# A change to a kernel

A Trainium2 kernel in Tile. Each change is traced through the code before it is run; then its result is given, and at the end why.

## The inputs

From the reference program:

~~~python
D_MODEL = 1024
BATCH = 1
SEQ = 2048
DEPTH = 1
DEC_BATCH = 8
DEC_SEQ = 16
PAST_LEN = 128
CHUNK = 64
GDN_HEADS = 4
GDN_HEAD_DIM = 128
GDN_WIDTH = GDN_HEADS * GDN_HEAD_DIM
SC_WIDTH = D_MODEL - GDN_WIDTH
GDN_CONV = 4
SC_CONV = 3
D_FF = -(-8 * D_MODEL // (3 * 256)) * 256
EPS = 1e-6
OFF_QKV = 3 * GDN_WIDTH
OFF_Z = OFF_QKV + GDN_WIDTH
OFF_B = OFF_Z + GDN_HEADS
OFF_A = OFF_B + GDN_HEADS
OFF_SB = OFF_A + SC_WIDTH
OFF_SC = OFF_SB + SC_WIDTH
IN_DIM = OFF_SC + SC_WIDTH
kernel_name = 'hybrid_gdn_shortconv_stream_step'
_drawn_inputs = setup_inputs
def setup_inputs(seed: int = 0) -> dict:
    key = jax.random.key(seed)
    ks = jax.random.split(key, 24)
    f32 = jnp.float32
    def nrm(k, shape, scale):
        return jax.random.normal(k, shape, f32) * scale
    def gain(k, shape):
        return 1.0 + 0.02 * jax.random.normal(k, shape, f32)
    dt = jnp.exp(jax.random.uniform(ks[9], (DEPTH, GDN_HEADS), f32, np.log(1e-3), np.log(1e-1)))
    return {
        'x_prompt': nrm(ks[0], (BATCH, SEQ, D_MODEL), 1.0),
        'x_sample': nrm(ks[1], (DEC_BATCH, DEC_SEQ, D_MODEL), 1.0),
        'cache_gdn_conv': nrm(ks[2], (DEPTH, DEC_BATCH, GDN_CONV - 1, 3 * GDN_WIDTH), 1.0),
        'state_gdn': nrm(ks[3], (DEPTH, DEC_BATCH, GDN_HEADS, GDN_HEAD_DIM, GDN_HEAD_DIM), 0.05),
        'cache_sc_conv': nrm(ks[4], (DEPTH, DEC_BATCH, SC_CONV - 1, SC_WIDTH), 1.0),
        'norm_mix_pre': gain(ks[5], (DEPTH, D_MODEL)),
        'w_in': nrm(ks[6], (DEPTH, D_MODEL, IN_DIM), D_MODEL ** -0.5),
        'conv_qkv_w': nrm(ks[7], (DEPTH, GDN_CONV, 3 * GDN_WIDTH), GDN_CONV ** -0.5),
        'a_log': jnp.log(jax.random.uniform(ks[8], (DEPTH, GDN_HEADS), f32, 1.0, 16.0)),
        'dt_bias': dt + jnp.log(-jnp.expm1(-dt)),
        'gdn_norm_w': gain(ks[10], (DEPTH, GDN_HEAD_DIM)),
        'conv_sc_w': nrm(ks[11], (DEPTH, SC_CONV, SC_WIDTH), SC_CONV ** -0.5),
        'w_o': nrm(ks[12], (DEPTH, D_MODEL, D_MODEL), D_MODEL ** -0.5),
        'norm_mix_post': gain(ks[13], (DEPTH, D_MODEL)),
        'norm_ffn_pre': gain(ks[14], (DEPTH, D_MODEL)),
        'w_gate': nrm(ks[15], (DEPTH, D_MODEL, D_FF), D_MODEL ** -0.5),
        'w_up': nrm(ks[16], (DEPTH, D_MODEL, D_FF), D_MODEL ** -0.5),
        'w_down': nrm(ks[17], (DEPTH, D_FF, D_MODEL), D_FF ** -0.5),
        'norm_ffn_post': gain(ks[18], (DEPTH, D_MODEL)),
    }
def setup_inputs(seed=0):
    import zlib
    import numpy as np
    out = dict(_drawn_inputs(seed))
    spreads = {}
    factors = {'gdn_norm_w': 5.744, 'norm_mix_post': 3.327, 'norm_ffn_pre': 3.429, 'norm_ffn_post': 5.037}
    for name, (base, spread) in spreads.items():
        noise = np.random.default_rng([zlib.crc32(name.encode()), seed]).standard_normal(out[name].shape)
        drawn = base * np.exp(spread * noise) if base else spread * noise
        out[name] = __import__('jax').numpy.asarray(drawn.astype(out[name].dtype))
    for name, factor in factors.items():
        out[name] = (out[name] * factor).astype(out[name].dtype)
    return out
~~~

## The kernel

This version passes the check below. Parts that the changes do not touch are left out, as marked.

~~~python
from contextlib import ExitStack
import numpy as np
import concourse.bass as bass
import concourse.tile as tile
from concourse import mybir
from concourse._compat import with_exitstack
F32 = mybir.dt.float32
F32R = mybir.dt.float32r
BF16 = mybir.dt.bfloat16
AF = mybir.ActivationFunctionType
ALU = mybir.AluOpType
PSUM = bass.MemoryType.PSUM
DRAM = bass.MemoryType.DRAM
P = 128
D = 1024
KD = D // P
# ... lines 17 to 23 left out
EPS = 1e-6
NEG = -1.0e30
GROUPS = [[0, 1, 2, 3], [4, 5, 6, 7], [8, 9, 10], [11, 12, 16], [13, 14, 15]]
PLACE = {t: (gi, i) for gi, g in enumerate(GROUPS) for i, t in enumerate(g)}
MAXT = max(len(g) for g in GROUPS)
# ... lines 29 to 49 left out
NDR = 4
# ... lines 51 to 67 left out
    same = (i[:, None] // LS) == (i[None, :] // LS)
# ... lines 69 to 100 left out
):
    nc = tc.nc
    V, A, G, T = nc.vector, nc.scalar, nc.gpsimd, nc.tensor
# ... lines 104 to 113 left out
    x2d = [dram.tile([P, D], F32, name=f"x2d{t}") for t in range(NT)]
# ... lines 115 to 125 left out
    def rstd(small, ss, n, scale, eps, tag):
        m = small.tile([P, n], F32, tag=tag[0] + "m", name=tag + "m")
        V.tensor_scalar(out=m, in0=ss, scalar1=scale, scalar2=eps, op0=ALU.mult, op1=ALU.add)
        r = small.tile([P, n], F32, tag=tag + "r", name=tag + "r")
        G.tensor_tensor(out=r, in0=m, in1=neghalf[:, :n], op=ALU.pow)
        return r
# ... lines 132 to 137 left out
    with ExitStack() as ph:
# ... lines 139 to 142 left out
        small = ph.enter_context(tc.tile_pool(name="small", bufs=2))
# ... lines 144 to 174 left out
        G.memset(ones_r.bitcast(F32), 1.0)
# ... lines 176 to 203 left out
        def x_rows_load(tiles, i, nx):
            if not i:
                nx["ss"] = small.tile([P, 2 * MAXT], F32, tag="xss", name="xss")
# ... lines 207 to 213 left out
        def x_rows(i, nx):
            for q, xt in enumerate(nx["xt"]):
                acc = nx["ss"][:, q * MAXT + i:q * MAXT + i + 1]
                with tc.issue_after(mark["A"].ins):
                    A.activation(xt, xt, AF.Square, accum_out=acc)
        def x_factors(tiles, nx):
            n = len(tiles)
            ss = nx["ss"]
            V.tensor_add(ss[:, :n], ss[:, :n], ss[:, MAXT:MAXT + n])
            nx["rg"] = diagonal(rstd(small, ss[:, :n], n, 1.0 / D, EPS, "x"), n)
# ... lines 224 to 240 left out
        def weights(j, gi):
# ... lines 242 to 244 left out
            if not (gi <= late or (gi == RAWG and j % 2)):
                wloads.append(nc.sync.dma_start(out=w2.bitcast(F32), in_=wsplit[j]))
                while stores:
                    stores.pop()()
# ... lines 249 to 251 left out
            for q in range(parts):
# ... lines 253 to 255 left out
                mark["rest"] = V.tensor_tensor(out=wl[:, c], in0=wr[:, c], in1=wh[:, c].bitcast(F32), op=ALU.subtract)
            wloads.append(wload)
            while stores and len(wloads) > 3:
                stores.pop(0)()
# ... lines 260 to 264 left out
        def fetch():
            if order:
                j, gi = order.pop(0)
# ... lines 268 to 283 left out
        def flush(ins=None):
            with tc.issue_after(ins.ins) if ins and held_silu else ExitStack():
                while held_silu:
                    held_silu.pop(0)()
        def segments(flat, pc, o, n):
            return flat[:, pc + o:pc + o + NS * n].rearrange("p (s x) -> p s x", s=NS)
        def conv_qkv(tiles, ci, ps, dst, rb):
# ... lines 291 to 297 left out
            G.tensor_copy(R[:, 0:3], hist[:, ci, :])
            evacuate(R[:, 3:3 + pc], ps[:, :pc], rb, 0, pc)
            G.tensor_copy(hist[:, ci, :], R[:, pc:pc + 3])
# ... lines 301 to 311 left out
            mark["V"] = taps(acc[:, :f], lambda d: R[:, d:d + f], w, 4)
# ... lines 313 to 324 left out
        def sumsq(ps, n, ss, h):
            sq = cp.tile([P, W1], F32, tag="cs", name="sq")
            A.activation(sq[:, :n * P], ps[:, :n * P], AF.Square)
            V.tensor_reduce(out=ss[:, :4 * n].rearrange("p (t h) -> p h t", h=H)[:, h], in_=sq[:, :n * P].rearrange("p (t d) -> p t d", d=P),
# ... lines 329 to 331 left out
        def finish_block(j, ps, g):
            tiles, n, rb = g["tiles"], g["n"], g["rb"]
# ... lines 334 to 376 left out
            if kind == "H":
# ... lines 378 to 381 left out
                G.tensor_copy(u[:, 0:2], shist[:, h, :])
                V.tensor_mul(u[:, 2:2 + pc], cs[:, :pc], ps[:, :pc])
                G.tensor_copy(shist[:, h, :], u[:, pc:pc + 2])
# ... lines 385 to 391 left out
                mark["V"] = taps(acc[:, :f], lambda d: u[:, d:d + f], w, 3)
            if kind == "B":
                acc = g["acc"]
                last = h == 3 and g["gi"] + 1 == len(GROUPS)
                yo = wk.tile([P, W1], F32, tag="ye", name="yo") if last else cp.tile([P, W1], F32, tag="cs", name="yo")
# ... lines 397 to 401 left out
                if last:
# ... lines 403 to 499 left out
        def key_norms(g):
            m = 4 * g["n"]
            ssk, c2, rt = g["ssk"], sm("c2"), sm("rt")
            V.tensor_scalar_add(ssk[:, :m], ssk[:, :m], EPS)
            G.tensor_tensor(out=rt[:, :m], in0=ssk[:, :m], in1=half[:, :m], op=ALU.pow)
# ... lines 505 to 520 left out
        def solve_load(g):
# ... lines 522 to 527 left out
            if n < MAXT:
                G.memset(pk, 0.0)
            if g["npr"] < n:
                G.memset(U[:, g["npr"]], 0.0)
# ... lines 532 to 552 left out
        def level_a(g):
            n, npr, ud, td = g["n"], g["npr"], g["ud"], g["td"]
            ps = bank()
            for i in range(npr):
                for h in range(H):
                    q = (4 * i + h) * 32
                    for b in (0, 64):
                        r1, r2 = slice(b, b + 32), slice(b + 32, b + 64)
                        T.matmul(ps[r2, q:q + 32], AU[r1, i, h, r2], td[r1, i, h, :], start=True, stop=True)
# ... lines 562 to 572 left out
        def level_b(g):
            npr, ud, xs = g["npr"], g["ud"], g["xs"]
            ps = bank()
            for i in range(npr):
                for h in range(H):
                    q = (4 * i + h) * 32
                    for b in (0, 64):
                        r1, r2 = slice(b, b + 32), slice(b + 32, b + 64)
                        T.matmul(ps[r2, q:q + 32], ud[r2, i, h, :], xs[r2, i, h, 0:32], start=True, stop=True)
                        T.matmul(ps[r1, q:q + 32], xs[r2, i, h, 0:32], ud[r2, i, h, :], start=True, stop=True)
            p4 = lambda r: ps[r, 0:128 * npr].rearrange("p (t h c) -> p t h c", t=npr, h=H)
            for b in (0, 64):
                r1, r2 = slice(b, b + 32), slice(b + 32, b + 64)
                V.tensor_scalar_mul(U[r1, :npr, :, r2], p4(r1), -1.0)
                if b == 0:
                    V.tensor_scalar_mul(AU[r2, :npr, :, r1], p4(r2), -1.0)
            G.memset(AU[0:32, :npr, :, 32:64], 0.0)
# ... lines 590 to 616 left out
        def out_norm(g, i, o):
# ... lines 618 to 621 left out
            V.tensor_scalar(out=e, in0=g["ssq"][:, 4 * i:4 * i + 4], scalar1=EPS, scalar2=P * P * EPS, op0=ALU.add, op1=ALU.mult)
            V.tensor_add(e, e, sso)
            f = rstd(small, e, H, 1.0 / P, 0.0, "of")
# ... lines 625 to 633 left out
                nc.scalar.dma_start(out=mixo[g["tiles"][i]], in_=ot)
            else:
                last_stores.append((mixo[g["tiles"][i]], ot))
# ... lines 637 to 683 left out
        def sample_start(g, i):
# ... lines 685 to 687 left out
            G.memset(kz, 0.0)
            G.memset(qz, 0.0)
            kl = AU[:, MAXT - 1]
            G.tensor_tensor(out=kl, in0=g["kt"][:, :, i, :], in1=bc(g["tl"][:, 4 * i:4 * i + 4]), op=ALU.mult)
            smp.update(kz=kz, qz=qz, kl=kl, neG=g["neG"][:, 4 * i:4 * i + 4], r=g["vt"][:, :, MAXT - 1], yt=[q[:, W1 - P:] for q in g["qT"]],
                       o=g["sz"][:, :, W1 - P:], ye=g["dt"][:, MAXT - 1, 0:2], pair=pair)
        def sample_head(g, i, h):
# ... lines 695 to 699 left out
            for z, src in ((kz, g["kT"][h]), (qz, g["qT"][h])):
                z2, s2 = (a.rearrange("p (j x) -> p j x", j=NS // 2) for a in (z, src[:, c]))
                for e in range(2):
                    G.tensor_copy(z2[:, :, 48 * e:48 * e + LS], s2[:, :, LS * e:LS * e + LS])
# ... lines 704 to 815 left out
        tiles = GROUPS[0]
# ... lines 817 to 821 left out
        G.memset(idle.bitcast(F32), 0.0)
# ... lines 823 to 833 left out
        for k, raw in enumerate(raws):
# ... lines 835 to 839 left out
            with tc.issue_after(mark["cast"].ins), tc.issue_after(mark["rest"].ins):
# ... lines 841 to 846 left out
                if k in (3, 7):
                    sq = sqs.pop()
                    squared = V.tensor_add(sqs[-1][:, :c], sqs[-1][:, :c], sq[:, :c])
                if k == 7:
                    sq = sqs.pop()
# ... lines 852 to 861 left out
        rx = rstd(small, psn[:, :2 * n].rearrange("p (t c) -> p t c", c=2)[:, :, 0], n, 1.0 / D, EPS, "x")
# ... lines 863 to 874 left out
        G.memset(hist, 0.0)
        G.memset(shist, 0.0)
# ... lines 877 to 886 left out
        G.memset(U, 0.0)
# ... lines 888 to 895 left out
        for gi, tiles in enumerate(GROUPS):
# ... lines 897 to 904 left out
            for slot, j in enumerate(SEQS[min(gi, 2)]):
                jj, *w = pending.pop(0)
# ... lines 907 to 909 left out
                for s, ks in enumerate((range(0, 3), range(3, 6), range(6, 8))):
# ... lines 911 to 922 left out
                    for f in events.pop(3 * slot + s, ()):
# ... lines 924 to 942 left out
        gpost = op.tile([P, D], F32, name="gpost")
        ojunk = op.tile([P, 512], BF16, name="ojunk")
        spare = [op.tile([P, D], F32, tag="hx", name="hx"), op.tile([P, KD, P], F32, tag="ht", name="ht"),
                 oa.tile([P, KD, P], F32, tag="mr", name="mr")]
        wo = {k: [oa.tile([P, D], F32R, name=f"{nm}{k}") for nm in ("woh", "wol")] for k in reversed(range(KD))}
# ... lines 948 to 955 left out
        for k in range(KD):
# ... lines 957 to 962 left out
            else:
                wr = op.tile([P, D], F32, tag="xo", name="wor", bufs=2)
# ... lines 965 to 972 left out
        def o_load(t):
# ... lines 974 to 980 left out
            xt = op.tile([P, D], F32, tag="xo", name="xo", bufs=2)
# ... lines 982 to 984 left out
        def o_tile(t):
            mr, xt = rows_in.pop(t)
            halves_m = [mix_split(mr[kh]) if t else ready_m[kh] for kh in range(2)]
            if t + 1 < NT:
                rows_in[t + 1] = o_load(t + 1)
            pss = [psd.tile([P, 512], F32, tag="d", name="dbank"), tbank()]
            for kh in range(2):
                mh, ml = halves_m[kh]
                for j in range(4):
                    k = 4 * kh + j
                    for ci, (m_, w_) in enumerate(((mh, woh), (mh, wol), (ml, woh))):
                        for n in range(2):
                            T.matmul(pss[n], m_[:, j, :], w_[k][:, n * 512:(n + 1) * 512],
                                     start=(k == 0 and ci == 0), stop=(k == KD - 1 and ci == 2))
            ss = op.tile([P, 4], F32, tag="oss", name="oss", bufs=2)
            for n in range(2):
                A.activation(ojunk, pss[n], AF.Square, accum_out=ss[:, n:n + 1])
            V.tensor_add(ss[:, 0:1], ss[:, 0:1], ss[:, 1:2])
            r = rstd(op, ss[:, 0:1], 1, 1.0 / D, EPS, "ox")
            for n in range(2):
                c = slice(n * 512, (n + 1) * 512)
                V.scalar_tensor_tensor(pss[n], pss[n], r, gpost[:, c], op0=ALU.mult, op1=ALU.mult)
                omark["V"] = V.tensor_add(xt[:, c], xt[:, c], pss[n])
            nc.scalar.dma_start(out=x2d[t], in_=xt)
            if t + 1 < NT:
                o_rows(t, xt, ss)
            else:
                omark["last"] = lambda: o_rows(t, xt, ss)
        def o_rows(t, xt, ss):
            for n in range(2):
                omark["A"] = A.activation(ojunk, xt[:, n * 512:(n + 1) * 512], AF.Square, accum_out=ss[:, 2 + n:3 + n])
            V.tensor_add(ss[:, 2:3], ss[:, 2:3], ss[:, 3:4])
            r = rstd(op, ss[:, 2:3], 1, 1.0 / D, EPS, "oy")
            hx = op.tile([P, D], F32, tag="hx", name="hx") if t else spare[0]
            V.tensor_scalar_mul(hx, xt, r)
            ht = op.tile([P, KD, P], F32, tag="ht", name="ht") if t else spare[1]
            for n in range(2):
                ps = pft.tile([P, 512], F32, tag="t", name="ftbank")
                for q in range(4):
                    k = 4 * n + q
                    T.transpose(ps[:, q * P:(q + 1) * P], hx[:, k * P:(k + 1) * P], ident)
                V.tensor_mul(ht[:, 4 * n:4 * n + 4, :], ps.rearrange("p (k c) -> p k c", k=4),
                             g_ffn[:, 4 * n:4 * n + 4].unsqueeze(2).broadcast_to([P, 4, P]))
            gi, i = FPLACE[t]
            nc.scalar.dma_start(out=hTd[gi][:, :, i * P:(i + 1) * P], in_=ht)
        for t in range(O_SPLIT):
            o_tile(t)
    nbank = [0]
    def fbank():
        i = nbank[0] % 8
        nbank[0] += 1
        pool, tag = (pft, "t") if i < 8 - NPD - NPT else (pst, "t") if i < 8 - NPD else (psd, "d")
        return pool.tile([P, 512], F32, tag=tag, name="fbank")
    dring, dprep, cast, wl = {}, [], [], []
    SUMS = ("sA", "sB", "sC", "sD")
    SUMF = range(12, 20, 2)
    def down_chunk(ch):
        c = len(FCHUNKS[ch]) // 2
        def load(q):
            r = []
            for f in (FCHUNKS[ch][2 * q], FCHUNKS[ch][2 * q + 1]):
                t = dr.tile([P, D], F32, tag="dr", name="dr", bufs=4)
                with tc.issue_after(wl[0].ins) if not dring else ExitStack():
                    nc.sync.dma_start(out=t, in_=w_dn[f])
                r += [t[:, :512], t[:, 512:]]
            return r
        def part(i, q):
            b11, b12, b21, b22 = raw[q]
            if i == 1:
                V.tensor_sub(b11, b12, b11)
            elif i == 2:
                V.tensor_sub(b12, b22, b12)
            elif i == 3:
                V.tensor_sub(b11, b22, b11)
            elif i == 5:
                V.tensor_sub(b11, b11, b21)
            v = (b11, b11, b12, b11, b21, b11, b22)[i]
            n = len(dring)
            m = n % NDW
            if NDR <= m < NDR + 2:
                w = [ks.tile([P, 512], F32R, tag=nm, name=nm) for nm in SUMS[2 * (m - NDR):2 * (m - NDR) + 2]]
            else:
                pool, b = (dr, NDR) if m < NDR else (da, NDQ) if m < NDR + 2 + NDQ else (dn, NDW - NDR - 2 - NDQ)
                w = pool.tile([P, 2, 512], F32R, tag="dw", name="dw", bufs=b)
# ... lines 1069 to 1075 stand in the diff
        for lo in range(0, c, 2):
            qs = range(lo, min(lo + 2, c))
            for q in qs:
                raw[q] = load(q)
                yield
            for i in range(7):
                for q in qs:
                    part(i, q)
                    yield
    def prep_step(n):
        for _ in range(n):
            if dprep:
                try:
                    next(dprep[0])
                except StopIteration:
                    dprep.pop(0)
    dorder = range(len(FCHUNKS))
    late = ctx.enter_context(ExitStack())
    KH = KD // 2
    PARTS = ("B11", "T3", "T1", "T2", "B21", "T4", "B22")
    HW = max(len(g) for g in FGROUPS) * P // 2
    with ExitStack() as ph:
        ks = ctx.enter_context(tc.tile_pool(name="ks", bufs=1, reuse_waits="tile"))
        fp = ph.enter_context(tc.tile_pool(name="fp", bufs=1, reuse_waits="tile"))
        def ffn_load(gi, fs):
            hw = len(FGROUPS[gi]) * P // 2
            for k in range(KD):
                h = fs.tile([P, 2 * HW], F32, tag="h", name="fh", bufs=KD)
                nc.sync.dma_start(out=h[:, :2 * hw], in_=hTd[gi][:, k, :])
                yield h
        def blocks(gi, hs, k):
            hw = len(FGROUPS[gi]) * P // 2
            return hs[k][:, :hw], hs[k][:, hw:2 * hw], hs[KH + k][:, :hw], hs[KH + k][:, hw:2 * hw]
        def ffn_sums(gi, hs, fs, sums=None, ks=range(KH)):
            hw = len(FGROUPS[gi]) * P // 2
            t3, t2 = sums or ([], [])
            for k in ks:
                b11, b12, b21, b22 = blocks(gi, hs, k)
                t3.append(fs.tile([P, HW], F32, tag="t3", name="ft3", bufs=KH)[:, :hw])
                V.tensor_sub(t3[k], b22, b12)
                V.tensor_sub(b12, b12, b11)
                t2.append(fs.tile([P, HW], F32, tag="t2", name="ft2", bufs=KH)[:, :hw])
                V.tensor_sub(t2[k], b22, b12)
            return t3, t2
        def ffn_prep(gi, hs, sums=None, fs=None):
            hw = len(FGROUPS[gi]) * P // 2
            t3, t2 = sums or ([], [blocks(gi, hs, k)[1] for k in range(KH)])
            X = {nm: ([], []) for nm in PARTS}
            for nm in PARTS:
                for k in range(KH):
                    b11, b12, b21, b22 = blocks(gi, hs, k)
                    if nm == "T3" and not sums:
                        t3.append(ks.tile([P, 512], F32R, tag=SUMS[k], name="ft3").bitcast(F32)[:, :hw])
                        V.tensor_sub(t3[k], b22, b12)
                    elif nm == "T1" and not sums:
                        V.tensor_sub(b12, b12, b11)
                    elif nm == "T2" and not sums:
                        V.tensor_sub(b12, b22, b12)
                    elif nm == "T4":
                        V.tensor_sub(t2[k], b21, t2[k])
                    v = t3[k] if nm == "T3" else {"B11": b11, "B21": b21, "B22": b22, "T1": b12}.get(nm, t2[k])
                    h = fp.tile([P, HW], F32R, tag=f"xh{nm}{k}", name="xh")
                    l = fp.tile([P, HW], F32R, tag=f"xl{nm}{k}", name="xl")
                    A.copy(h[:, :hw], v)
                    V.tensor_sub(l[:, :hw], v, h[:, :hw].bitcast(F32))
                    X[nm][0].append(h)
                    X[nm][1].append(l)
                yield X
        with tc.tile_pool(name="fs", bufs=1, reuse_waits="tile") as fs:
            hload = ffn_load(0, fs)
            hs = [next(hload) for _ in range(KH)]
            o_tile(O_SPLIT)
            hs += hload
            prep = ffn_prep(0, hs, fs=fs)
            for i in range(len(PARTS)):
                with tc.issue_after(omark["A"].ins), tc.issue_after(omark["V"].ins):
                    hid = next(prep)
                if i + 1 < len(PARTS):
                    o_tile(O_SPLIT + 1 + i)
        fe = ph.enter_context(tc.tile_pool(name="fe", bufs=1, reuse_waits="tile"))
# ... lines 1156 to 1160 left out
        def gu_weights(gi, f):
            pool = fb if (gi * NF + f) % 2 else fe
            rg = pool.tile([P, D], F32, tag="rg", name="rg")
            ru = pool.tile([P, D], F32, tag="ru", name="ru")
            a11, a12, a21, a22 = rg[:, :512], rg[:, 512:], ru[:, :512], ru[:, 512:]
            e0 = V if gi else G
# ... lines 1167 to 1181 left out
            for i, (v, e) in enumerate(((a11, e0), (s[2], V), (s[0], G), (s[1], V), (a12, e0), (a22, e0), (s[3], V))):
# ... lines 1183 to 1193 left out
        def ffetch(n=7):
            if n == 7 and not forder:
                return
            if not fpend or len(fpend[-1][2]) == 7:
                gi, f = forder.pop(0)
# ... lines 1199 to 1201 left out
        def product(ps, w, b, first):
            wh, wl = w
            bh, bl = b
            hw = ps.shape[-1]
            for k in range(KH):
                c = slice(k * P, (k + 1) * P)
                for ci, (w_, b_) in enumerate(((wh, bh), (wh, bl), (wl, bh))):
                    T.matmul(ps, w_[:, c], b_[k][:, :hw], start=(first and k == 0 and ci == 0),
                             stop=(k == KH - 1 and ci == 2), skip_group_check=not first)
        def gu_start(gi, f, X):
            hw = len(FGROUPS[gi]) * P // 2
            g_, f_, W, _ = fpend[0]
            assert (g_, f_) == (gi, f)
            banks = [fbank()[:, :hw] for _ in range(4)]
            for b, w, nm in zip(banks, W, ("B11", "T3", "T1", "T2")):
                product(b, w, X[nm], True)
            return banks
        for t in range(O_SPLIT + len(PARTS), NT):
            if t == NT - 1:
                ffetch(NWE)
            o_tile(t)
        ps_a.close()
        fb = ph.enter_context(tc.tile_pool(name="fb", bufs=1, reuse_waits="tile"))
        side = ExitStack()
        ffetch(7 - NWE)
        def gate_up(gi, f, X, banks):
            n = len(FGROUPS[gi])
            hw = n * P // 2
            g_, f_, W, _ = fpend.pop(0)
            def ct(nm):
                return fb.tile([P, HW], F32, tag=nm, name=nm)[:, :hw]
            w = dict(zip(("A12", "A22", "S4"), W[4:]))
            b1, b3, b4, b2 = banks
            s1, s7, s5 = ct("m1"), ct("m7"), ct("m5")
            A.copy(s1, b1)
            A.copy(s7, b3)
            ins = A.copy(s5, b4)
            with tc.issue_after(ins.ins):
                while fstores:
                    nc.scalar.dma_start(**fstores.pop(0))
            product(b1, w["A12"], X["B21"], False)
            product(b3, w["A22"], X["T4"], False)
            product(b4, w["S4"], X["B22"], False)
            ffetch()
            u2 = ct("u2")
            V.tensor_add(u2, s1, b2)
            (V if gi else G).tensor_tensor(out=s7, in0=s7, in1=s5, op=ALU.add)
            sg0 = ct("m5")
            A.activation(sg0, b1, AF.Silu)
            c21, c12 = ct("c21"), ct("c12")
            V.tensor_add(c21, u2, b3)
            (V if gi else G).tensor_tensor(out=s7, in0=s7, in1=u2, op=ALU.add)
            V.tensor_add(c12, u2, b4)
            gmark["A"] = A.activation(c12, c12, AF.Silu)
            ch, kk = FCH[f]
            q, c = kk // 2, len(FCHUNKS[ch]) // 2
            if kk % 2 == 0:
                a11 = fb.tile([P, HW], F32, tag="a11", name="a11", bufs=2)
                a21 = fb.tile([P, HW], F32, tag="a21", name="a21", bufs=2)
                held[gi] = a11, a21
                v1, v2 = a11[:, :hw], a21[:, :hw]
            else:
                a11, a21 = held[gi]
                pt = fb.tile([P, 6, HW], F32, tag="pt", name="pt")
                v1, v2 = pt[:, 3, :hw], pt[:, 4, :hw]
            V.tensor_mul(v1, c21, sg0)
            gmark["V"] = V.tensor_mul(v2, s7, c12)
            if n % 2:
                for vi, v in enumerate((v1, v2)):
                    fstores.append(dict(out=lastd[ch][:, kk % 2, q, vi * 64:vi * 64 + 64], in_=v[:, hw - 64:hw]))
            if kk % 2:
                a11, a21, a12, a22 = a11[:, :hw], a21[:, :hw], v1, v2
                V.tensor_add(pt[:, 0, :hw], a21, a22)
                V.tensor_sub(pt[:, 1, :hw], a11, a21)
                V.tensor_sub(pt[:, 2, :hw], pt[:, 0, :hw], a11)
                V.tensor_sub(pt[:, 5, :hw], pt[:, 2, :hw], a12)
                for j in range(n // 2):
                    fstores.append(dict(out=partd[gi][ch][j, :, 1:7, q, :], in_=pt[:, :, j * P:(j + 1) * P]))
            else:
                fstores.append(dict(out=partd[gi][ch][:, :, 0, q, :].rearrange("j p c -> p j c"),
# ... lines 1282 to 1288 stand in the diff
                *_, hid = ffn_prep(gi, hs, t3)
            for f in range(NF):
                gate_up(gi, f, hid, gu_start(gi, f, hid))
                if (gi, f) == (0, 0):
                    omark["last"]()
                    ps_o.close()
                    fd = side.enter_context(tc.tile_pool(name="fd", bufs=1, reuse_waits="tile", side="right"))
                if f == 3 and gi + 1 < len(FGROUPS):
                    hload, hs = ffn_load(gi + 1, fd), []
                if gi + 1 < len(FGROUPS):
                    if 4 <= f < 4 + KD:
                        with tc.issue_after(wl[0].ins):
                            hs.append(next(hload))
                    if f in SUMF:
                        with tc.issue_after(gmark["V"].ins):
                            t3 = ffn_sums(gi + 1, hs, fd, t3 if f > SUMF[0] else None, [SUMF.index(f)])
                elif f == 2:
                    side.close()
                    dr = late.enter_context(tc.tile_pool(name="dr", bufs=1, reuse_waits="tile", side="right"))
                    c = len(FCHUNKS[0]) // 2
                    a = dr.tile([P, 2, c * P], F32, tag="ar0", name="ar0")
                    with tc.issue_after(wl[0].ins):
                        nc.sync.dma_start(out=a, in_=partd[0][0][0, :, 0:2].rearrange("p i q c -> p i (q c)"))
                    first_parts = [dr.tile([P, 2, c * P], F32R, name=f"as0{i}") for i in range(3)]
                elif f == 4:
                    with tc.issue_after(gmark["A"].ins), tc.issue_after(gmark["V"].ins):
                        for i, b in enumerate(first_parts[:2]):
                            A.copy(b[:, 0], a[:, i])
                            V.tensor_sub(b[:, 1], a[:, i], b[:, 0].bitcast(F32))
                    a = dr.tile([P, 2, c * P], F32, tag="ar0", name="ar0")
                    with tc.issue_after(wl[0].ins):
                        nc.sync.dma_start(out=a[:, 0], in_=partd[0][0][1, :, 0].rearrange("p q c -> p (q c)"))
                    dprep += [down_chunk(ch) for ch in dorder]
                    prep_step(1)
                elif f == 7:
                    with tc.issue_after(gmark["A"].ins), tc.issue_after(gmark["V"].ins):
                        b = first_parts[2]
                        A.copy(b[:, 0], a[:, 0])
                        V.tensor_sub(b[:, 1], a[:, 0], b[:, 0].bitcast(F32))
                    prep_step(1)
                elif 10 <= f < 12 + NDR:
                    with tc.issue_after(gmark["A"].ins), tc.issue_after(gmark["V"].ins):
                        prep_step(1)
    with ExitStack() as ph:
        da = ph.enter_context(tc.tile_pool(name="da", bufs=1, reuse_waits="tile"))
        dn = ph.enter_context(tc.tile_pool(name="dn", bufs=1, reuse_waits="tile"))
        MC = max(len(c) for c in FCHUNKS)
        def acc_add(dst, ps, eng=V):
            if eng is V:
                V.tensor_add(dst, dst, ps)
            else:
                G.tensor_tensor(out=dst, in0=dst, in1=ps, op=ALU.add)
        def rows(u):
            gi, j = u
            g, hw = FGROUPS[gi][0] * P, len(FGROUPS[gi]) * P // 2
            n = P if j < len(FGROUPS[gi]) // 2 else 64
            return [(g + j * P, n), (g + hw + j * P, n)]
        yr = y.rearrange("t p d -> (t p) d")
        def load_x2(xt, p0, r0, n):
            while n:
                t, o = divmod(r0, P)
                m = min(n, P - o)
                nc.sync.dma_start(out=xt[p0:p0 + m], in_=x2d[t][o:o + m])
                p0, r0, n = p0 + m, r0 + m, n - m
        def split(v, e, first=False):
            n = v.shape[-1]
            a = da.tile([P, 2, MC * P // 2], F32R, tag="as", name="as", bufs=NDA)
            ins = A.copy(a[:, 0, :n], v)
            if first:
                cast[:] = [ins]
            e.tensor_tensor(out=a[:, 1, :n], in0=v, in1=a[:, 0, :n].bitcast(F32), op=ALU.subtract)
            return a
        def load_parts(src, lo, hi):
            n = src.shape[-2] * P
            a = da.tile([P, 4 * MC * P // 2], F32, tag="ar", name="ar", bufs=3)
            a = a[:, :(hi - lo) * n].rearrange("p (i c) -> p i c", c=n)
            nc.sync.dma_start(out=a, in_=src[:, lo:hi].rearrange("p i q c -> p i (q c)"))
            return [a[:, i] for i in range(hi - lo)]
        def product(ps, ch, a, i, start):
            c = len(FCHUNKS[ch]) // 2
            while (ch, i, c - 1) not in dring:
                prep_step(1)
            for q in range(c):
                w = dring[ch, i, q]
                for ci, (x_, y_) in enumerate(((0, 0), (0, 1), (1, 0))):
                    T.matmul(ps, a[:, x_, q * P:(q + 1) * P], w[y_], start=(start and q == 0 and ci == 0),
                             stop=(q == c - 1 and ci == 2), skip_group_check=True)
        def finish(v, places, tail=False, hold=False):
            m = dr.tile([P, D], F32, tag="dr", name="xm", bufs=4).rearrange("p (h c) -> p h c", h=2) if tail else None
            m = [m[:, h] for h in range(2)] if tail else v
            xt = dr.tile([P, D], F32, tag="dr", name="xr", bufs=4)
            for p0, (r0, n) in places:
                load_x2(xt, p0, r0, n)
            ss = dn.tile([P, 2], F32, tag="ss2", name="fss2", bufs=2)
            for h in range(2):
                A.activation(junk, v[h], AF.Square, accum_out=ss[:, h:h + 1])
                if tail:
                    ins = V.tensor_mul(m[h], v[h], gpo[:, 512 * h:512 * h + 512])
            V.tensor_add(ss[:, 0:1], ss[:, 0:1], ss[:, 1:2])
            r = rstd(dn, ss[:, 0:1], 1, 1.0 / D, EPS, "f3" if tail else "f2")
            if not tail:
                for h in range(2):
                    ins = V.tensor_mul(v[h], v[h], gpo[:, 512 * h:512 * h + 512])
            def rest(h, ins=None):
                c = slice(512 * h, 512 * h + 512)
                with tc.issue_after(ins.ins) if ins else ExitStack():
                    ins = V.scalar_tensor_tensor(xt[:, c], m[h], r, xt[:, c], op0=ALU.mult, op1=ALU.add)
                for p0, (r0, n) in places:
                    (nc.scalar if (tail or hold) and not h else nc.sync).dma_start(out=yr[r0:r0 + n, c], in_=xt[p0:p0 + n, c])
                return ins
# ... lines 1399 to 1408 stand in the diff
            else:
                acc_add(dst, ps)
        def down_pair(ch, u, last):
            gi, j = u
            c = len(FCHUNKS[ch]) // 2
            end = ch == len(FCHUNKS) - 1
            src = partd[gi][ch][j]
            duo = pairs.index(u) < 2
            ready = first_parts[:2] if (ch, u) == (0, pairs[0]) else first_parts[2:] if (ch, u) == (0, pairs[1]) else []
            if duo:
                parts = ready + load_parts(src, len(ready), 7 if len(ready) == 2 else 4)
                yield
            else:
                parts = load_parts(src, 0, 2) + load_parts(src, 2, 4)
            if u == pairs[1] and not ch or u != pairs[1] and ch or not duo:
                parts += load_parts(src, 4, 7)
            if u not in acc:
                acc[u] = dn.tile([P, 4, 512], F32, name=f"acc{gi}_{j}")
            a1, a3, a2, a4 = (acc[u][:, i] for i in range(4))
            b1, b2, b3, b4 = (fbank() for _ in range(4))
            for i, (b, mid, dst) in enumerate(((b1, True, a4), (b2, True, a4), (b3, True, a4), (b4, True, a4),
                                               (b1, False, a1), (b2, False, a2), (b3, False, a3))):
                if i == 3 and len(parts) == 4:
                    parts += load_parts(src, 4, 7)
                e = V if i in ((0,) if end else (0, 3)) or (duo and not ch and len(ready) < 2) else G
                product(b, ch, ready[i] if i < len(ready) else split(parts[i], e, duo and not ch), i, mid)
                if dst is a4 and i:
                    acc_add(a4, b)
                else:
                    evac(dst, b, ch)
                if last:
                    prep_step(c)
                if duo:
                    yield
            if end:
# ... lines 1444 to 1450 stand in the diff
            src = lastd[ch]
            a1, a2 = load_parts(src, 0, 2)
            if u not in acc:
                acc[u] = [dn.tile([P, 512], F32, name=f"accs{h}") for h in range(2)]
            c1, c2 = acc[u]
            b1, b2 = fbank(), fbank()
            a1, a2 = split(a1, V), split(a2, V)
            product(b1, ch, a1, 0, True)
            product(b2, ch, a1, 1, True)
            evac(c2, b1, ch)
            product(b1, ch, a2, 4, False)
            product(b2, ch, a2, 6, False)
            end = ch == len(FCHUNKS) - 1
            with tc.high_priority() if end else ExitStack():
                evac(c1, b1, ch)
                acc_add(c2, b2)
            if end:
                r1, r2 = rows(u)
                finish(acc[u], [(0, r1), (64, r2)], True)
        pairs = [(gi, j) for gi, g in enumerate(FGROUPS) for j in range(len(g) // 2)]
        single = (len(FGROUPS) - 1, len(FGROUPS[-1]) // 2)
        acc, held_rows = {}, []
        for ch, chunk in enumerate(FCHUNKS):
            end = ch == len(FCHUNKS) - 1
            if ch == 2:
                gpo = dn.tile([P, D], F32, name="gpo")
                nc.sync.dma_start(out=gpo, in_=rows_[1].partition_broadcast(P))
                junk = dn.tile([P, 512], BF16, name="junkd")
            spare = 0 if end else NDW - 7 * (len(chunk) // 2) + 2
            duo = [down_pair(ch, u, False) for u in pairs[:2]]
            for i in (0, 1, 0, 0, 1, 1) + (0, 1) * 5 if not ch else (0, 1) * 8:
                next(duo[i])
            for d in duo:
                next(d, None)
            cast.clear()
            if not end:
                down_single(ch, single)
            for k, u in enumerate(pairs[2:], 2):
                for _ in down_pair(ch, u, k == len(pairs) - 1):
                    pass
                if k <= 6:
                    prep_step(spare * (k - 1) // 5 - spare * (k - 2) // 5)
            if end:
                down_single(ch, single)
def pack(i):
    f = {k: np.asarray(v) for k, v in i.items()}
    a = {}
    a["x"] = np.concatenate([f["x_prompt"].reshape(16, P, D), f["x_sample"].reshape(1, P, D)])
    xt = a["x"].reshape(NT * P, D).T.reshape(KD, P, NT * P)
    a["xT"] = np.concatenate([xt[:, :, t * P:(t + 1) * P] for g in GROUPS for t in g], axis=2)
    a["xs0"] = a["xT"][:, :, :len(GROUPS[0]) * P]
    w = f["w_in"][0]
    off = {"q": 0, "k": 512, "v": 1024, "z": 1536, "B": 2056, "C": 2568, "H": 3080}
    order = [("k", h) for h in range(4)] + [("v", h) for h in range(4)] + [("q", h) for h in range(4)]
    order += [("z", h) for h in range(4)]
    for b in range(4):
        order += [("C", b), ("H", b), ("B", b)]
    a["w_in"] = np.stack([w[:, off[c] + P * b:off[c] + P * (b + 1)].reshape(KD, P, P).transpose(1, 0, 2) for c, b in order])
    w_ba = w[:, 2048:2056].reshape(KD, P, 8).transpose(1, 0, 2)
    a["w_o"] = f["w_o"][0].reshape(KD, P, D)
    gu = np.stack([f["w_gate"][0], f["w_up"][0]])
    a["w_gu"] = gu.reshape(2, KD, P, NF, P).transpose(3, 0, 2, 1, 4)
    a["w_dn"] = f["w_down"][0].reshape(NF, P, D)
    conv_w = f["conv_qkv_w"][0].reshape(4, 12, P).transpose(2, 1, 0)
    sc_w = f["conv_sc_w"][0].reshape(3, 4, P).transpose(2, 1, 0)
    gates = np.zeros((P, 6), np.float32)
    gates[:, 0:4] = f["a_log"].reshape(1, 4)
    gates[:16, 4] = ([-1.0] * 4 + [1.0] * 4) * 2
    gates[4:8, 5] = f["dt_bias"].reshape(4)
    a["cache_c"] = f["cache_gdn_conv"][0].reshape(NS, 3, 12, P).transpose(3, 2, 0, 1)
    a["cache_s"] = f["cache_sc_conv"][0].reshape(NS, 2, 4, P).transpose(3, 2, 0, 1)
    a["state"] = f["state_gdn"][0]
    a["vecs"] = np.concatenate([f["norm_mix_pre"][0].reshape(KD, P).T, f["norm_ffn_pre"][0].reshape(KD, P).T,
                                f["gdn_norm_w"][0].reshape(1, P).T, conv_w.reshape(P, 48), sc_w.reshape(P, 12),
                                w_ba.reshape(P, 64), gates], axis=1)
    a["rows"] = np.concatenate([f["norm_mix_post"], f["norm_ffn_post"]])
    a["consts"] = shape_constants()
    return {k: np.ascontiguousarray(v) for k, v in a.items()}
_OUTS = [("y", (NT, P, D)), ("conv_p", (P, 12, 3)), ("sc_p", (P, 4, 2)), ("state_p", (P, H, P)),
         ("conv_s", (P, 12, NS, 3)), ("sc_s", (P, 4, NS, 2)), ("state_s", (NS, H, P, P))]
def kernel(**inputs):
# ... lines 1532 to 1544 left out
    return (
        o["y"][:16].reshape(1, 2048, D),
        o["y"][16].reshape(8, 16, D),
# ... lines 1548 to 1554 left out
~~~

## The check

Each version is built for the chip and then run in the instruction-level simulator with its race detector on. The run must end, and the outputs must be finite and agree with the reference within bounds. A version can fail by a data race, a semaphore race, a deadlock, NaN or inf, wrong values, a read of memory that it has not written, or a refusal by the build. The simulator fills memory that was never written with NaN and refuses most reads of bytes that still belong to an earlier tile. Tile gives a tile its slot at its first write; tiles of one tag take their slots in the order in which the code first writes them, while other ready work may be reordered; a deadlock over slots is found when the kernel is built.

## Change 1, to the kernel above

~~~diff
--- before.py
+++ after.py
@@ -1069,7 +1069,7 @@
                 w = [w[:, 0], w[:, 1]]
             with tc.issue_after(cast[0].ins) if cast else ExitStack():
                 A.copy(w[0], v)
-            e = V if n % 3 == 2 else G
+            e = V if n % 3 == 2 or (NDR + 2 <= n < 14 and n % 3) else G
             e.tensor_tensor(out=w[1], in0=v, in1=w[0].bitcast(F32), op=ALU.subtract)
             dring[ch, i, q] = w
         raw = {}
@@ -1282,7 +1282,7 @@
                                     in_=v1[:, :n // 2 * P].rearrange("p (j c) -> p j c", c=P)))
             if gi + 1 == len(FGROUPS) and f + 1 == NF:
                 while fstores:
-                    nc.sync.dma_start(**fstores.pop(0))
+                    nc.scalar.dma_start(**fstores.pop(0))
         held, first_parts, gmark, fstores = {}, [], {}, []
         for gi in range(len(FGROUPS)):
             if gi:
@@ -1399,10 +1399,13 @@
             if hold:
                 held_rows.append(rest)
                 return
+            if tail:
+                ins = held_rows[0](0, ins)
             for h in range(2):
-                if tail:
-                    held_rows[0](h, ins)
-                ins = rest(h)
+                ins = rest(h, ins if tail else None)
+            if tail:
+                for q, h in ((0, 1), (1, 0), (1, 1)):
+                    ins = held_rows[q](h, ins)
         def evac(dst, ps, ch):
             if ch == 0:
                 A.copy(dst, ps)
@@ -1444,7 +1447,7 @@
                 V.tensor_sub(a2, a4, a2)
                 V.tensor_sub(a3, a4, a3)
                 r1, r2 = rows(u)
-                finish((a1, a3), [(0, r1)])
+                finish((a1, a3), [(0, r1)], hold=last)
                 finish((a2, a4), [(0, r2)], hold=last)
             yield
         def down_single(ch, u):
~~~

### Trace

1. The hunks.
 - Hunk 1, in `part`: the low-half subtraction goes to V where `NDR + 2 <= n < 14 and n % 3`. It touches `w[0]`, `w[1]`, `v`.
 - Hunk 2, in `gate_up`: the last flush of `fstores` moves from `nc.sync` to `nc.scalar`. It touches `partd`, `lastd` and the source `pt`.
 - Hunk 3, in `finish`: for the tail the order becomes held 0 half 0, own half 0, own half 1, held 0 half 1, held 1 half 0, held 1 half 1, chained through `ins`. It touches tag "dr" tiles, `r`, and `y`.
 - Hunk 4, in `down_pair`: the first `finish` of the last pair gets `hold=last`, so `held_rows` holds two closures. It touches the tiles those closures keep: `xt`, `r`, `v`.

2. Hunk 1. `NDR = 4`, so n from 6 to 13 is affected. n = 6, 9 and 12 have n % 3 = 0 and stay on G. n = 8 and 11 were on V already. n = 7, 10 and 13 move from G to V. The operation is a two-input fp32 subtract in SBUF, which VectorE has, with the same operands and output. Its read follows `A.copy(w[0], v)` through the tile's tracked dependency. No later trip changes, since n >= 14 keeps the old rule. A later V write to `v`, such as `V.tensor_sub(b11, b11, b21)`, is behind the read by that tracking too. Only the engine's load changes.

3. Hunk 2. The condition is `gi + 1 == len(FGROUPS) and f + 1 == NF`, so this happens once. ScalarE's queue can issue DMAs, and the other `fstores` flush in the same function already names `nc.scalar`. The DRAM reads in `load_parts` go through `nc.sync`. Does the queue change lose an order? The Trainium skill's DMA page says that two DMAs are not ordered by a queue at all, only by a completion semaphore; `partd` and `lastd` are allocated in lines left out, but the reads on a different queue from the earlier `nc.scalar` stores already need the tracked wait. Nothing here rested on sharing the sync queue, as far as the printed lines show.

4. Hunks 3 and 4, names and indices. `finish` runs in `down_pair` only under `if end:`. `last` is `k == len(pairs) - 1`, so one pair holds. It appends `rest` for (a1, a3) as `held_rows[0]`, then for (a2, a4) as `held_rows[1]`. `down_single(ch, single)` comes after at the end chunk, so both entries exist when `finish(..., True)` indexes them. `ins` in the tail is the last `V.tensor_mul(m[h], ...)`, so `ins.ins` is defined. `rest` returns its own V instruction. All six halves are emitted once: no row of `y` is lost.

5. Tag "dr", `bufs=4`. Does holding one more `xt` exceed it? First writes in code order: `xr` of the first finish, `xr` of the second, `xr` of the tail by `load_x2`, then `xm` of the tail by `V.tensor_mul`. That is four tiles alive at once, in four slots. Earlier `xr` tiles end with their own stores, which wait on nothing here. Four fits, with none to spare.

6. The scalar `r`. A held closure reads `r` in `V.scalar_tensor_tensor(xt[:, c], m[h], r, ...)`. It comes from `rstd(dn, ss[:, 0:1], 1, 1.0 / D, EPS, "f3" if tail else "f2")`, and there `r = small.tile([P, n], F32, tag=tag + "r", ...)`. So both held finishes use tag "f2r" of pool `dn`, created with `bufs=1`; no `bufs` is passed at the tile. One slot serves both. Call them r1 and r2. The first write of r2, `G.tensor_tensor(out=r, in0=m, ...)`, must wait until r1 is released, that is, until both `held_rows[0](0, ...)` and `held_rows[0](1, ...)` have read it. Before the change, the first finish read its `r` at once, so only one "f2r" was held, and the tail's "f3r" has its own slot.

7. Is that wait merely a delay? Since other ready work may be reordered, r2's pow could sit until the tail has run held 0. So what does the tail need? Its `rstd` writes `m = small.tile([P, n], F32, tag=tag[0] + "m", ...)`. For "f2" and "f3" alike, `tag[0] + "m"` is "fm", also one slot in `dn`. First writes in code order are m1 (first finish), m2 (second), mt (tail). m1 is freed by r1's pow. m2 is written by V and freed only when r2's pow has read it.

8. Following the edges from there:
 - mt's write waits for m2's slot, hence for r2's pow.
 - r2's pow waits for r1's slot, hence for `held_rows[0](1, ins)`.
 - In the new tail, `held_rows[0](1, ins)` has `tc.issue_after(ins.ins)` with `ins` the V instruction of the tail's `rest(1, ins)`.
 - That `rest(1, ...)` reads the tail's `r` ("f3r"), written by a pow that reads mt.
 
 So mt waits on itself. Could m2 be skipped, with mt written first? No: tiles of one tag are first written in code order, and m2 comes before mt, with one slot. Could held 0 half 1 go early? Its `issue_after` edge stands, since both instructions are on V.

9. Other resources in the same place. `ss` has tag "ss2" with `bufs=2`: ss1 is freed by m1's write, ss2 by m2's, so the tail's `ss` gets a slot and adds no edge. `acc` tiles carry their own names. `tail` products and `evac` are not in the cycle. Nothing rescues it by another route: the only exits are a second slot for "f2r" or "fm", and the code gives neither.

10. Weighing. Hunks 1 and 2 leave results and order intact on the printed lines. Hunk 4 with hunk 3's chain makes a cycle over the slots of "f2r" and "fm" that no schedule avoids: r2 needs r1's last reader, that reader is chained behind the tail's rows, and those need the "fm" slot that m2 holds until r2 is written. A deadlock over slots is found when the kernel is built, so that is the expected first failure, ahead of any value or race. The forecast is a deadlock.

Verdict before the run: it deadlocks (chance of passing: 4 in 100).

### Result

The version deadlocked.

~~~text
DeadlockException: Deadlock detected!
Tile f2r_24895 (needed by I-24896, InstTensorTensor from kernel.py::130) is waiting for a slot of tag 'f2r' (without tag= or offset=, a tile's tag is its name) of pool 'dn' (bufs=1); all of that tag's slots are held by f2r_24882.
Tile f3m_24958 (needed by I-24959, InstTensorScalarPtr from kernel.py::128) is waiting for a slot of tag 'fm' of pool 'dn' (bufs=1); all of that tag's slots are held by f2m_24893.
If the tiles on a line above must be live at the same time, raise bufs= for their tag or give some of them another tag.
  line 1544, in kernel: with tile.TileContext(nc, schedule_with_timeline_sim=TLS) as tc:
~~~

## Trying a fix

Steps 6 to 8 found it: I-24896 at line 130 is the second held pow, blocked by f2r_24882 of held row 0. I-24959 at line 128 is the tail's, blocked by f2m_24893. A separate `r` slot per held closure cuts the cycle.

~~~diff
--- before.py
+++ after.py
@@ -1386,5 +1386,5 @@
                     ins = V.tensor_mul(m[h], v[h], gpo[:, 512 * h:512 * h + 512])
             V.tensor_add(ss[:, 0:1], ss[:, 0:1], ss[:, 1:2])
-            r = rstd(dn, ss[:, 0:1], 1, 1.0 / D, EPS, "f3" if tail else "f2")
+            r = rstd(dn, ss[:, 0:1], 1, 1.0 / D, EPS, "f3" if tail else f"f2{len(held_rows)}")
             if not tail:
                 for h in range(2):
~~~

Held row 0 takes tag "f20r" and held row 1 takes "f21r", so the second pow no longer waits for the tail and frees "fm". The tag of `m` stays "fm". The cost is one more [P, 1] slot in `dn`, whose remaining space is not printed. Tag "dr" needs exactly its four slots. A race behind the moved stores is possible, but nothing printed points to one. Chance of passing: 87 in 100.

The patched version passed the check.

The run confirms that a second `r` slot breaks the cycle and that one more `[P, 1]` slot fits in `dn`; the patched version was not run on a chip. It cures the fault for the check: every hunk stays, and no order is added. The price is that slot. A second slot for `fm` is another place to mend (not run). The hunks passed together, so none is proven alone.

## Why change 1 failed

The deciding rule is Tile's: in a tag with one slot, the next tile's first write waits for the last reader of the tile before it, and first writes keep code order. The message shows the two waits and their holders; the link back through the held closures is read from the code.

Before the change, the last pair's first `finish` read its `r` at once, so the slot came free before the second `finish` wrote its own.

On a chip. The build stops while the instructions are being ordered, so no program exists and nothing reaches a chip.

The trace in hindsight. The forecast was right, and steps 6 to 8 decided it. Step 9 says "the only exits are a second slot for "f2r" or "fm""; that "only" is too strong, since the edge from `held_rows[0](1, ins)` to the tail's rows comes from the order in hunk 3, and calling it before both of the tail's own rows would break the cycle too (not run). The counts hold: n = 7, 10 and 13 move engine, six halves, four `dr` tiles. Step 3 says that two DMAs "are not ordered by a queue at all"; that is too wide, since within one ring a later packet's write comes after an earlier packet's read. The case there is a read after a write, which a ring does not order, so its conclusion stands. Step 3 leaned partly on left-out allocations of `partd` and `lastd`. The patched version keeps hunks 1 and 2 and passes, which settles those doubts for this check.

To carry over. When a change defers the reader of a tile, list the later tiles that must wait for its slot, and the tiles that must wait for slots which those waiting writes would free. Check that the deferred reader needs none of these tiles to be written before it can run.
